# A change to a kernel

A Trainium2 kernel in Tile. Each change is traced through the code before it is run; then its result is given, and at the end why.

## The inputs

From the reference program:

~~~python
D_MODEL = 1024
BATCH = 1
SEQ = 1024
DEPTH = 2
CHUNK = 64
Q_BLOCK = 128
NORM_EPS = 1e-6
SB_HEADS = 8
SB_HEAD_DIM = 64
SB_WIDTH = SB_HEADS * SB_HEAD_DIM
POOL_WINDOWS = (2, 4, 8, 16)
POOL_GROUPS = len(POOL_WINDOWS)
POOL_WIDTH = D_MODEL - SB_WIDTH
POOL_GROUP_DIM = POOL_WIDTH // POOL_GROUPS
EVEN_IN_WIDTH = 3 * SB_WIDTH + POOL_WIDTH
EVEN_MIX_WIDTH = SB_WIDTH + POOL_WIDTH
GLA_HEADS = 4
GLA_KEY_WIDTH = D_MODEL // 2
GLA_VALUE_WIDTH = D_MODEL
GLA_KEY_DIM = GLA_KEY_WIDTH // GLA_HEADS
GLA_VALUE_DIM = GLA_VALUE_WIDTH // GLA_HEADS
GLA_GATE_RANK = 16
GLA_TAU = 16.0
ODD_IN_WIDTH = 2 * GLA_KEY_WIDTH + 2 * GLA_VALUE_WIDTH + GLA_GATE_RANK
FFN_HIDDEN = 2816
CONV_WIDTH = 3
N_EVEN = (DEPTH + 1) // 2
N_ODD = DEPTH // 2
kernel_name = "hybrid_stickbreak_pool_gla_convffn"
_drawn_inputs = setup_inputs
def setup_inputs(seed: int = 0) -> dict:
    key = jax.random.key(seed)
    ks = jax.random.split(key, 20)
    f32 = jnp.float32
    def nrm(k, shape, scale):
        return jax.random.normal(k, shape, f32) * scale
    return {
        "x": nrm(ks[0], (BATCH, SEQ, D_MODEL), 1.0),
        "mix_norm_even": 1.0 + nrm(ks[1], (N_EVEN, D_MODEL), 0.02),
        "w_in_even": nrm(ks[2], (N_EVEN, D_MODEL, EVEN_IN_WIDTH), D_MODEL ** -0.5),
        "sb_q_gain": 1.0 + nrm(ks[3], (N_EVEN, SB_HEAD_DIM), 0.02),
        "sb_k_gain": 1.0 + nrm(ks[4], (N_EVEN, SB_HEAD_DIM), 0.02),
        "pool_w": nrm(ks[5], (N_EVEN, POOL_GROUPS, POOL_GROUP_DIM, POOL_GROUP_DIM), POOL_GROUP_DIM ** -0.5),
        "pool_scale": 1.0 + nrm(ks[6], (N_EVEN, POOL_WIDTH), 0.1),
        "w_out_even": nrm(ks[7], (N_EVEN, EVEN_MIX_WIDTH, D_MODEL), EVEN_MIX_WIDTH ** -0.5),
        "mix_norm_odd": 1.0 + nrm(ks[8], (N_ODD, D_MODEL), 0.02),
        "w_in_odd": nrm(ks[9], (N_ODD, D_MODEL, ODD_IN_WIDTH), D_MODEL ** -0.5),
        "gla_w_a2": nrm(ks[10], (N_ODD, GLA_GATE_RANK, GLA_KEY_WIDTH), GLA_GATE_RANK ** -0.5),
        "gla_b_a": nrm(ks[11], (N_ODD, GLA_KEY_WIDTH), 0.01),
        "gla_o_gain": 1.0 + nrm(ks[12], (N_ODD, GLA_VALUE_DIM), 0.02),
        "w_out_odd": nrm(ks[13], (N_ODD, GLA_VALUE_WIDTH, D_MODEL), GLA_VALUE_WIDTH ** -0.5),
        "ffn_norm": 1.0 + nrm(ks[14], (DEPTH, D_MODEL), 0.02),
        "ffn_w_up": nrm(ks[15], (DEPTH, D_MODEL, 2 * FFN_HIDDEN), D_MODEL ** -0.5),
        "ffn_conv_w": nrm(ks[16], (DEPTH, CONV_WIDTH, 2 * FFN_HIDDEN), CONV_WIDTH ** -0.5),
        "ffn_conv_b": nrm(ks[17], (DEPTH, 2 * FFN_HIDDEN), 0.01),
        "ffn_w_down": nrm(ks[18], (DEPTH, FFN_HIDDEN, D_MODEL), FFN_HIDDEN ** -0.5),
    }
def setup_inputs(seed=0):
    import zlib
    import numpy as np
    out = dict(_drawn_inputs(seed))
    spreads = {}
    factors = {'mix_norm_even': 2.816,
     'sb_q_gain': 8.0,
     'sb_k_gain': 8.0,
     'mix_norm_odd': 3.473,
     'gla_b_a': 22.145,
     'gla_o_gain': 21.871,
     'ffn_norm': 2.878,
     'ffn_conv_b': 6.012}
    for name, (base, spread) in spreads.items():
        noise = np.random.default_rng([zlib.crc32(name.encode()), seed]).standard_normal(out[name].shape)
        drawn = base * np.exp(spread * noise) if base else spread * noise
        out[name] = __import__('jax').numpy.asarray(drawn.astype(out[name].dtype))
    for name, factor in factors.items():
        out[name] = (out[name] * factor).astype(out[name].dtype)
    return out
~~~

## The kernel

This version passes the check below. Parts that the changes do not touch are left out, as marked.

~~~python
import itertools
from contextlib import ExitStack
from types import SimpleNamespace
import numpy as np
import concourse.bass as bass
import concourse.tile as tile
from concourse import mybir
from concourse.masks import make_identity
from concourse._compat import with_exitstack
F32 = mybir.dt.float32
R32 = mybir.dt.float32r
AF = mybir.ActivationFunctionType
ALU = mybir.AluOpType
P = 128
T = 1024
D = 1024
KT = D // P
NT = T // P
EPS = 1e-6
MASK = 1e30
HEADS = 8
HD = 64
NPAIR = HEADS // 2
POOLG = 4
HALO = 16
GH = 4
GDK = 128
GDV = 256
RANK = 16
NCH = T // 64
TAU = 16.0
FH = 2816
FT = FH // P
FGROUP = 2
WARM = 24
C_MIXE = 0
C_FFN0 = 8
C_MIXO = 16
C_FFN1 = 24
C_QG = 32
C_KG = 33
C_PS = 34
C_BA = 38
C_OG = 42
C_CONV = 44
NPAR = C_CONV + 2 * 4 * 2 * FT
# ... lines 47 to 69 left out
):
    nc = tc.nc
    V, S, G, PE = nc.vector, nc.scalar, nc.gpsimd, nc.tensor
    PSUM = bass.MemoryType.PSUM
    ctx.enter_context(tc.manual_schedule(engines={mybir.EngineType.PE}))
    const = ctx.enter_context(tc.tile_pool(name="const", bufs=1))
    wpool = ctx.enter_context(tc.tile_pool(name="wpool", bufs=2))
    hpool = ctx.enter_context(tc.tile_pool(name="hpool", bufs=16))
    small = ctx.enter_context(tc.tile_pool(name="small", bufs=2))
    xpool = ctx.enter_context(tc.tile_pool(name="xpool", bufs=11))
    psum = ctx.enter_context(tc.tile_pool(name="psum", bufs=1, space=PSUM))
    dram = ctx.enter_context(tc.tile_pool(name="dram", bufs=1, space=bass.MemoryType.DRAM))
    def slot(dtype, name):
        return xpool.tile([P, T], dtype, tag="x", name=name)
    turns = {}
    def share_out(**uses):
        turns.clear()
        turns.update({u: itertools.cycle(b) for u, b in uses.items()})
    def bank(tag):
        return psum.tile([P, 512], F32, tag=f"bank{next(turns[tag])}", name=tag)
    share_out(lin=(0, 1), z=(2, 3), t=(4, 5), d=(6, 7))
    HALVES = [slice(0, 512), slice(512, 1024)]
    ORDER = [0, 4, 1, 5, 2, 6, 3, 7]
    split_ins = [None, None]
    def load_split(src, pool=None, tags=("whi", "wlo", "wraw"), eng=None, nb=2, raw=None, parts=None,
                   fetched=None):
        srcs = src if isinstance(src, list) else [src]
        n = sum(a.free_size() for a in srcs)
        pool = pool or wpool
        if fetched is not None:
            raw = fetched
        elif raw is None:
            raw = (pool if len(tags) > 2 else wpool).tile([P, n], F32, tag=tags[2] if len(tags) > 2 else "wraw",
                                                      name="wraw", bufs=2 if "draw" in tags else 1)
        hi = pool.tile([P, n], R32, tag=tags[0], name="whi", bufs=nb)
        lo = pool.tile([P, n], R32, tag=tags[1], name="wlo", bufs=nb)
        def fetch(cs):
            if not isinstance(src, list):
                split_ins[1] = nc.sync.dma_start(raw[:, cs], src[:, cs]).ins
                return
            c = 0
            for a in src:
                to = raw[:, c:c + a.free_size()]
                nc.sync.dma_start(to if len(a.shape) == 2 else to.rearrange("p (m k) -> p m k", k=a.shape[2]), a)
                c += a.free_size()
        def part(cs, eng=eng):
            if fetched is None:
                fetch(cs)
            split_ins[0] = S.copy(hi[:, cs], raw[:, cs]).ins
            (eng or V).tensor_tensor(lo[:, cs], raw[:, cs], hi[:, cs].bitcast(F32), op=ALU.subtract)
        if parts is not None:
            parts.extend(lambda cs=cs, e=e: part(cs, e) for cs, e in zip(HALVES, (V, eng)))
        else:
            part(slice(0, n))
        return hi, lo
    def mm3(out, w, a, first, last):
        (wh, wl), (ah, al) = w, a
        n = len(out)
        for i in range(n):
            PE.matmul(out[i], wh, ah[i], start=first, stop=False)
        for i in range(n):
            PE.matmul(out[i], wh, al[i], start=False, stop=False)
        for i in range(n):
            PE.matmul(out[i], wl, ah[i], start=False, stop=last)
    def halves(t):
        return [t[:, cs] for cs in HALVES]
    def run(*gens):
        for g in gens:
            for _ in g:
                pass
    class Filler:
        def __init__(self):
            self.gens, self.debt = [], 0.0
        def add(self, *gens):
            self.gens += gens
# ... lines 145 to 178 left out
    def primed(gen, load):
        c = next(gen)
        load()
        yield c
        yield from gen
# ... lines 184 to 186 left out
        ps = [bank(tag), bank(tag)]
# ... lines 188 to 197 left out
    def linear_h(src, h, evac, ks=None, eng=None, tag="lin"):
        w = load_split(src, eng=eng) if not isinstance(src, tuple) else src
        ks = ks or list(range(KT))
        for cs in HALVES:
            ps = bank(tag)
            for n, k in enumerate(ks):
                sl = slice(n * P, (n + 1) * P)
                mm3([ps], (w[0][:, sl], w[1][:, sl]), ([h[k][0][:, cs]], [h[k][1][:, cs]]),
                    n == 0, n == len(ks) - 1)
                yield 0.65
            evac(cs, ps)
    class Norm:
        def __init__(self, gain_col, acc_tile, sq_tile, add_eng=None):
            self.col, self.acc_tile, self.sq_tile = gain_col, acc_tile, sq_tile
            self.h, self.add_eng, self.n, self.first = [None] * KT, add_eng, 0, None
        def add(self, x, parts=None, k=None):
            k = self.n if k is None else k
            self.n += 1
            hi = hpool.tile([P, T], R32, tag="h", name="h_hi")
            lo = hpool.tile([P, T], R32, tag="h", name="h_lo")
# ... lines 218 to 231 left out
            def add_up():
                (self.add_eng or (V if self.n == KT else G)).tensor_tensor(self.acc, self.acc, sq, op=ALU.add)
# ... lines 234 to 242 left out
        def behind(self):
            st = ExitStack()
            for ins in self.last:
                st.enter_context(tc.issue_after(ins))
            return st
        def stats(self, tag):
            st = bank(tag)
            for j in range(NT):
                PE.matmul(st[:, 2 * j:2 * j + 2], self.acc[:, j * P:(j + 1) * P], ones[:, 0:2],
                          start=True, stop=True, skip_group_check=True)
            rt = small.tile([P, NT], F32, tag="rt", name="rt")
            S.activation(rt, st[:, 0:2 * NT].rearrange("p (j c) -> p j c", c=2)[:, :, 0],
                         AF.Sqrt, scale=1.0 / D, bias=epsc)
            V.reciprocal(rstd_tok, rt)
            self.dg = self.sq_tile()
            V.tensor_tensor(self.dg.rearrange("p (j m) -> p j m", m=P),
                            ident.unsqueeze(1).to_broadcast([P, NT, P]),
                            rstd_tok.unsqueeze(2).to_broadcast([P, NT, P]), op=ALU.mult)
        def spread(self, tags):
            for cs in HALVES:
                bc = bank(next(tags))
                PE.matmul(bc, ones, self.dg[:, cs], start=True, stop=True)
                S.copy(rstd_bc[:, cs], bc)
    class NormBlocks(Norm):
        def __init__(self, layer, gain_col, acc_tile, sq_tile):
            Norm.__init__(self, gain_col, acc_tile, sq_tile)
            self.layer, self.n = layer, 0
            self.b11, self.b12, self.b21, self.b22 = [], [], [], []
        def block(self, src, g=None):
            t = hpool.tile([P, T], R32, tag="h", name="blk")
            hi, lo = t[:, 0:512], t[:, 512:T]
            a = S.activation(hi, src, AF.Copy, scale=g)
            b = V.scalar_tensor_tensor(lo, src, g, hi.bitcast(F32), op0=ALU.mult, op1=ALU.subtract)
            self.last = a.ins, b.ins
            return t
        def add(self, m, x):
            xs[m] = dram.tile([P, T], F32, tag=f"xs{self.layer}_{m}", name="xs")
# ... lines 280 to 301 left out
    prm = const.tile([P, NPAR], F32, name="prm")
    nc.sync.dma_start(prm[:, 0:C_CONV], par[:, 0:C_CONV])
    cntc = const.tile([P, 4, 16], F32, name="cntc")
    ident = const.tile([P, P], F32, name="ident")
    make_identity(nc, ident)
    ones = const.tile([P, P], F32, name="ones")
    G.memset(ones, 1.0)
    warm = bank("d")
    for _ in range(WARM):
        PE.matmul(warm[:, 0:P], ones, ones, start=True, stop=True, skip_group_check=True)
    epsc = const.tile([P, 1], F32, name="epsc")
    G.memset(epsc, EPS)
    ind2 = const.tile([P, 2], F32, name="ind2")
# ... lines 315 to 317 left out
    rstd_bc = const.tile([P, T], F32, name="rstd_bc")
    rstd_tok = const.tile([P, NT], F32, name="rstd_tok")
    nbig = const.tile([P, P], R32, name="nbig")
    later = const.tile([P, P], R32, name="later")
    def pcol(c):
        return prm[:, c:c + 1]
    ev = ExitStack()
    ep = ev.enter_context(tc.tile_pool(name="even", bufs=2, reuse_waits="tile"))
    def etile(tag, dtype=F32, n=T, bufs=2):
        return ep.tile([P, n], dtype, tag=tag, name=tag, bufs=bufs)
# ... lines 328 to 353 left out
    def value_weights(half):
        return [load_split(wv[half, c], ep if half == 0 else None, ("ath", "atl") if half == 0 else ("whi", "wlo"))
                for c in range(2)]
# ... lines 357 to 382 left out
    def load(name, src, **kw):
        loaded[name] = load_split(src, **kw)
    def qk_prep(p, start=None, then=None):
        if start is not None:
            qg = slot(F32, "qg")
        else:
            pair = qd, kd = [[dram.tile([P, T], F32, tag=f"{n}{p}_{i}", name=n) for i in range(2)] for n in "qk"]
        sc = small.tile([P, 2, NT, 2], F32, tag="sc", name="sc")
        sqs = {}
        def square(i, cs, ps):
            sqs[i, cs.start] = sq = etile("sq", F32, 512, 2)
            S.activation(sq, ps, AF.Square)
        def stats(i):
            st = bank("t" if start is None else "d")
            for j in range(NT):
                sq = sqs[i, 512 * (j // 4)]
                PE.matmul(st[:, 2 * j:2 * j + 2], sq[:, (j % 4) * P:(j % 4 + 1) * P], ind2,
                          start=True, stop=True, skip_group_check=True)
            rb = rstd_tok.unsqueeze(2).to_broadcast([P, NT, 2])
            V.tensor_tensor(sc[:, i], st[:, 0:16].rearrange("p (j c) -> p j c", c=2), rb, op=ALU.mult)
            V.tensor_tensor(sc[:, i], sc[:, i], rb, op=ALU.mult)
        def q_evac(cs, ps):
            g = pcol(C_QG)
            if start is not None:
                S.activation(qg[:, cs], ps, AF.Copy, scale=g)
                square(0, cs, ps)
                return
            t = etile("hq", R32, T, 1)
            S.activation(t[:, 0:512], ps, AF.Copy, scale=g)
            V.scalar_tensor_tensor(t[:, 512:T], ps, g, t[:, 0:512].bitcast(F32), op0=ALU.mult, op1=ALU.subtract)
            square(0, cs, ps)
            for i in range(2):
                nc.sync.dma_start(qd[i][:, cs], t[:, HALVES[i]].bitcast(F32))
        kg = etile("kg", F32, T, 1)
        def k_evac(cs, ps):
            S.activation(kg[:, cs], ps, AF.Copy, scale=pcol(C_KG))
            square(1, cs, ps)
# ... lines 420 to 443 left out
        qsc = small.tile([P, 2, NT * 2], F32, tag="qsc", name="qsc", bufs=3)
# ... lines 445 to 454 left out
        for _ in range(W3):
# ... lines 456 to 525 left out
    def pool_out(g, late=False):
        ob = o_b[g]
        gh, gl = load_split(poolw[g], ep, ("gh", "gl"), nb=1, fetched=praw[g])
        if late:
            ph, pl = (hpool.tile([P, T], R32, tag="h", name=n) for n in ("ph", "pl"))
        else:
            ph, pl = (wpool.tile([P, T], R32, tag=t, name=n) for t, n in (("whi", "ph"), ("wlo", "pl")))
        S.copy(ph, ob)
        V.tensor_sub(pl, ob, ph.bitcast(F32))
        for _ in range(W4):
# ... lines 536 to 541 left out
        if not late:
            o_d[g] = dram.tile([P, T], F32, tag=f"ob{g}", name="ob")
# ... lines 544 to 546 left out
    first, last = [5, 6, 0, 1, 2, 7], [4, 3]
    def out_w(m):
        return [woe[m][:, P:6 * P], wol[0][:, m * P:(m + 1) * P]]
    def split_h(k):
        if k - NPAIR in o_d:
            return load_split(o_d[k - NPAIR], hpool, ("h", "h"), nb=16, eng=G)
        src = o_a[k] if k < NPAIR else o_b[k - NPAIR]
        mh = hpool.tile([P, T], R32, tag="h", name="mh")
        ml = hpool.tile([P, T], R32, tag="h", name="ml")
        S.copy(mh, src)
        V.tensor_sub(ml, src, mh.bitcast(F32))
        return mh, ml
# ... lines 559 to 592 left out
    def out_tile(m, w, both=False):
        x[m] = slot(F32, "x")
        nc.sync.dma_start(x[m], xT[m * P:(m + 1) * P, :])
        for css in [HALVES] if both else [[cs] for cs in HALVES]:
            pss = [bank("lin") for _ in css]
            for n, k in enumerate((0, 7, 6, 1, 2, 5)):
                sl = slice(first.index(k) * P, (first.index(k) + 1) * P)
                mm3(pss, (w[0][:, sl], w[1][:, sl]), [[t[:, cs] for cs in css] for t in mix[k]], n == 0, n == 5)
                yield 0.65 * len(css)
            for cs, ps in zip(css, pss):
                V.tensor_tensor(x[m][:, cs], x[m][:, cs], ps, op=ALU.add)
# ... lines 604 to 638 left out
    def weights(u):
        n, pt, z, first_ = u.n, u.pt, u.z, u.above is None
        if not first_:
            V.tensor_copy(pt[:, n:n + 1], u.above.pt[:, 0:1])
        pr = pt[:, 0:n][:, ::-1]
        V.tensor_tensor_scan(pr, pr, z[:, ::-1], 1.0 if first_ else u.above.pt[:, 0:1],
                             op0=ALU.mult, op1=ALU.bypass)
        u.bt = etile("bt", F32, 512, 2)
        V.tensor_tensor(u.bt[:, 0:n], z, pt[:, 1:n + 1], op=ALU.mult)
    def transpose(u):
# ... lines 649 to 652 left out
        at = u.grp["at"]
        if u.c not in at:
            at[u.c] = (ep.tile([P, 4, 256], R32, tag="ath", name="ath"),
                       ep.tile([P, 4, 256], R32, tag="atl", name="atl"))
# ... lines 657 to 661 left out
    def outputs(grp):
        p, a, g, at = grp["p"], grp["a"], grp["g"], grp["at"]
# ... lines 664 to 673 left out
        vl = small.tile([P, 256], F32, tag="ov", name="ov", bufs=1)
# ... lines 675 to 687 left out
        for cs, ps in zip(HALVES, pss[0:2]):
            q_evac(cs, ps)
        for cs, ps in zip(HALVES, pss[2:4]):
# ... lines 691 to 708 left out
    def pool_pair(g, then):
        return [(pool_in(g, lambda: load(("x", g - 1), wxb[g - 1], eng=G)), 10.4), (pool_in(g - 1, then), 10.4)]
    seg = {
        (0, 0): [(prep1, 21.0)],
        (0, 1): pool_pair(3, lambda: load(("q", 2), wqk[2], eng=G)),
        (1, 0): [(pool_out(3), 1.3), (qk_prep(2), 26.0)],
        (1, 1): [(pool_out(2), 1.3), (values(1), 20.7)],
        (2, 0): [(qk_prep(3, then=lambda: load(("x", 1), wxb[1], eng=G)), 26.0)],
        (2, 1): pool_pair(1, lambda: load("o", out_w(0))),
        (3, 0): [(out_first(), 59.6)],
        (3, 1): [],
    }
    RATES = [0.915, 0.656, 0.822, 0.93, 0.975, 0.8, 0.743]
    F1, F2 = 0.442, 0.5
    FIX = 0
# ... lines 724 to 729 left out
    LAG = 2
    N = len(units)
    for s in range(-LAG, N):
        rate = 0.0
        if s + LAG < N:
            u = units[s + LAG]
            if (u.p, u.a) != cur:
                if (u.p, u.a) != (3, 1):
                    todo = seg[u.p, u.a]
                    if cur is not None:
                        fl.drain([g for g, _ in todo])
                        fl.add(*(g for g, _ in todo))
# ... lines 742 to 758 left out
        fl.fill(rate * F2)
        if done is not None:
            outputs(done)
        fl.fill(rate * (1 - F1 - F2))
    w_last = load_split(out_w(KT - 1), ep, ("qs", "kh"))
    fl.drain()
    outputs(pend)
# ... lines 766 to 768 left out
    xs = [None] * KT
    norm = NormBlocks(0, C_FFN0, lambda: slot(F32, "nacc"), lambda: slot(F32, "nsq"))
    ws = [load_split([woe[:, :, 0:P].rearrange("m p k -> p m k")]), load_split(wol[1])]
    ev.close()
    added = {}
    def add_tiles(ws, acts, tags, ms):
        n = len(ws)
        pss = {m: [bank(next(tags)), bank(next(tags))] for m in ms}
        for i, cs in enumerate(HALVES):
            for m in ms:
                sl = slice(m * P, (m + 1) * P)
                for k in range(n):
                    mm3([pss[m][i]], (ws[k][0][:, sl], ws[k][1][:, sl]),
                        ([acts[k][0][:, cs]], [acts[k][1][:, cs]]), k == 0, k == n - 1)
                added[m] = V.tensor_tensor(x[m][:, cs], x[m][:, cs], pss[m][i], op=ALU.add).ins
    def accumulate(ws, acts, tags, after=None):
        for m in range(KT):
            add_tiles(ws, acts, tags, [m])
            if after is not None:
                after(m)
    def winograd(up, nm, wt, us, tm):
        T0, T1 = HALVES
        def ut(name, n=T, dtype=R32):
            return up.tile([P, n], dtype, name=name, tag=name)
        raw_g, s12, s34 = (ut(n, T, F32) for n in ("raw_g", "s12", "s34"))
        s12h, s12l, s34h, s34l, a22 = (ut(n) for n in ("s12h", "s12l", "s34h", "s34l", "a22"))
        A, raws = {}, {}
        def load_g(i):
            nc.sync.dma_start(raw_g, wt(i)[1])
        def load_a(i):
            raws[i] = wpool.tile([P, T], F32, tag="wraw", name="wraw", bufs=1)
            nc.sync.dma_start(raws[i], wt(i)[0])
        def load_s4(i):
            nc.sync.dma_start(s34[:, T1], wt(i)[0][:, T1])
        loads = (load_g, load_a, load_s4)
        def sums(i):
            V.tensor_tensor(s12[:, T0], raw_g[:, T0], raw_g[:, T1], op=ALU.add)
            V.tensor_tensor(s12[:, T1], raws[i][:, T0], s12[:, T0], op=ALU.subtract)
            G.dma_start(s34[:, T1], s12[:, T1], accum_op=ALU.add)
            V.tensor_tensor(s34[:, T0], raws[i][:, T0], raw_g[:, T0], op=ALU.subtract)
        def split_a11(i, to=None):
            A[i] = to or [wpool.tile([P, T], R32, tag=n, name=n) for n in ("whi", "wlo")]
            split(*A[i], raws[i])
        def split(hi, lo, src):
            S.copy(hi, src)
            V.tensor_sub(lo, src, hi.bitcast(F32))
        def split_s12():
            split(s12h, s12l, s12)
        def split_s34():
            split(s34h, s34l, s34)
        def split_a22():
            split(a22[:, T0], a22[:, T1], raw_g[:, T1])
        def prod(a, rt, ps, first=True):
            for k in range(4):
                sl = slice(k * P, (k + 1) * P)
                (wh, wl), (ah, al) = (a[0][:, sl], a[1][:, sl]), (rt[k][:, T0], rt[k][:, T1])
                for n, (w, m) in enumerate(((wh, ah), (wh, al), (wl, ah))):
                    PE.matmul(ps, w, m, start=first and k == 0 and n == 0, stop=k == 3 and n == 2,
                              skip_group_check=True)
        ngain = small.tile([P, 4], F32, tag="ngain", name="ngain", bufs=1)
        S.activation(ngain, prm[:, nm.col + 4:nm.col + 8], AF.Copy, scale=-1.0)
        rhs = {n: [None] * 4 for n in ("T1", "T2", "T3", "T4")}
        def rblock(n, k):
            if n == "T4" and k < 3:
                t = slot(R32, "T4")
            elif n == "T1":
                t = hpool.tile([P, T], R32, tag="h", name="blk")
            else:
                t = ut(f"{n}_{k}")
            src = {"T1": x[k][:, T0], "T3": x[k][:, T1], "T2": x[k + 4][:, T1], "T4": x[k + 4][:, T0]}[n]
            split(t[:, T0], t[:, T1], src)
            rhs[n][k] = t
        def rsums(k):
            lo_, hi_, g, ng = x[k], x[k + 4], pcol(nm.col + k + 4), ngain[:, k:k + 1]
            V.tensor_tensor(lo_[:, T0], lo_[:, T1], lo_[:, T0], op=ALU.subtract)
            V.scalar_tensor_tensor(lo_[:, T1], hi_[:, T1], g, lo_[:, T1], op0=ALU.mult, op1=ALU.subtract)
            V.scalar_tensor_tensor(hi_[:, T1], hi_[:, T1], ng, lo_[:, T0], op0=ALU.mult, op1=ALU.add)
            V.scalar_tensor_tensor(hi_[:, T0], hi_[:, T0], g, hi_[:, T1], op0=ALU.mult, op1=ALU.add)
        def scaled(dst, cs):
            V.tensor_tensor(dst, dst, rstd_bc[:, cs], op=ALU.mult)
        class Pair:
            def __init__(self, i):
                self.i = i
                tmp, self.ua, self.ug = tm[0], us[2 * i % 3], us[(2 * i + 1) % 3]
                self.p1, self.u2, self.u3 = tmp[:, T0], tmp[:, T1], tmp[:, T0]
                self.A, self.B, self.C, self.D = (bank(t) for t in ("lin", "z", "t", "d"))
            def P1(self):
                self.ah, self.al = A.pop(self.i)
                prod((self.ah, self.al), nm.b11, self.A)
                S.copy(self.p1, self.A)
            def P5(self):
                prod((s12h[:, T0], s12l[:, T0]), rhs["T1"], self.B)
            def P6(self):
                prod((s12h[:, T1], s12l[:, T1]), rhs["T2"], self.A, False)
                S.copy(self.u2, self.A)
            def P2(self):
                prod((self.ah[:, T1], self.al[:, T1]), nm.b21, self.C)
                V.tensor_tensor(self.ua[:, T0], self.p1, self.C, op=ALU.add)
            def P7(self):
                prod((s34h[:, T0], s34l[:, T0]), rhs["T3"], self.A, False)
                S.copy(self.u3, self.A)
                V.tensor_tensor(self.ug[:, T1], self.u3, self.B, op=ALU.add)
            def P4(self):
                prod((a22[:, T0], a22[:, T1]), rhs["T4"], self.D)
            def D21(self):
                V.tensor_tensor(self.ug[:, T0], self.u3, self.D, op=ALU.add)
            def P3(self):
                prod((s34h[:, T1], s34l[:, T1]), nm.b22, self.B, False)
                V.tensor_tensor(self.ua[:, T1], self.u2, self.B, op=ALU.add)
        return SimpleNamespace(**{n: v for n, v in locals().items() if n in WNAMES.split()})
    WNAMES = 'load_g load_a load_s4 sums split split_a11 split_a22 split_s12 split_s34 rblock rsums scaled Pair raw_g s12 s34 s12h s12l s34h s34l a22'
    def ffn(layer, nm, after, ow, mixt, onward=None):
        ev = ExitStack()
        up = ev.enter_context(tc.tile_pool(name=f"up{layer}", bufs=1, reuse_waits="tile"))
        T0, T1 = HALVES
        def raw_a(i):
            raw = wpool.tile([P, T], F32, tag="wraw", name="wraw", bufs=1)
            nc.sync.dma_start(raw, wup[layer, i])
            hi = wpool.tile([P, T], R32, tag="whi", name="whi")
            lo = wpool.tile([P, T], R32, tag="wlo", name="wlo")
            S.copy(hi, raw)
            V.tensor_sub(lo, raw, hi.bitcast(F32))
            return raw, hi, lo
        us, tm = [], []
        w = winograd(up, nm, lambda i: (wup[layer, i], wup[layer, FT + i]), us, tm)
        sums, split, split_a11, split_a22 = w.sums, w.split, w.split_a11, w.split_a22
        split_s12, split_s34, load_g, load_a, load_s4 = w.split_s12, w.split_s34, w.load_g, w.load_a, w.load_s4
        rblock, rsums, scaled, Pair = w.rblock, w.rsums, w.scaled, w.Pair
        s12, s34, s12h, s12l, s34h, s34l = w.s12, w.s34, w.s12h, w.s12l, w.s34h, w.s34l
        loads = (load_g, load_a, load_s4)
        def conv(m, u, c):
            b = C_CONV + (layer * 2 * FT + m) * 4
            S.activation(c, u, AF.Identity, scale=pcol(b + 2), bias=pcol(b + 3))
            V.scalar_tensor_tensor(c[:, 1:], u[:, :T - 1], pcol(b + 1), c[:, 1:],
                                   op0=ALU.mult, op1=ALU.add)
            V.scalar_tensor_tensor(c[:, 2:], u[:, :T - 2], pcol(b), c[:, 2:],
                                   op0=ALU.mult, op1=ALU.add)
        AHEAD = 3
        first = []
        for i, hl, raw, tag in ((0, (s12h, s12l), s12, "lin"), (FT, (s34h, s34l), s34, "z")):
            nc.sync.dma_start(raw, wup[layer, i])
            split(*hl, raw)
            first.append((hl, [bank(tag), bank(tag)]))
        def plain_tile(w, ps, n):
            k = ORDER[n]
            rt = (nm.b11[k], nm.b12[k]) if k < 4 else (nm.b21[k - 4], nm.b22[k - 4])
            sl = slice(k * P, (k + 1) * P)
            mm3(ps, (w[0][:, sl], w[1][:, sl]), ([t[:, T0] for t in rt], [t[:, T1] for t in rt]),
                n == 0, n == KT - 1)
        def first_tile(n):
            for w, ps in first:
                plain_tile(w, ps, n)
        def plain(i, tags, amid=None):
            w, ps = raw_a(i)[1:], [bank(t) for t in tags]
            for n in range(KT):
                plain_tile(w, ps, n)
                if n == 4 and amid is not None:
                    amid()
            return ps
        otags = itertools.cycle("td")
        add_tiles(ow, mixt, otags, ORDER[:AHEAD])
        for n, m in enumerate(ORDER):
            if n >= AHEAD:
                add_tiles(ow, mixt, otags, [m])
            nm.add(m, x[m])
            if n >= AHEAD:
                first_tile(n - AHEAD)
        for k in range(4):
            rsums(k)
            for n in ("T4", "T2", "T3"):
                rblock(n, k)
        for n in range(KT - AHEAD, KT):
            first_tile(n)
        nm.stats("t")
        ps = plain(1, "td", lambda: nm.spread(iter("dt")))
        def evacuate(ps):
            us.append(slot(F32, "u"))
            for cs, b in zip(HALVES, ps):
                V.tensor_tensor(us[-1][:, cs], b, rstd_bc[:, cs], op=ALU.mult)
        for b in [b for _, b in first] + [ps]:
            evacuate(b)
        ps = plain(FT + 1, ("lin", "z"))
        for k in range(4):
            rblock("T1", k)
        for ld in loads:
            ld(2)
        with nm.behind():
            split_a22()
            sums(2)
            split_a11(2)
            split_s12()
            split_s34()
        tm.append(slot(F32, "tm"))
        even = slot(F32, "even")
        cs_ = [slot(F32, "c") for _ in range(3)]
        blocks = []
        ready = []
        def first_down():
            raw = wpool.tile([P, T], F32, tag="wraw", name="wraw", bufs=1)
            for j, t in enumerate((w.raw_g, s12, s34, raw)):
                nc.sync.dma_start(t[:, T0], wdn[layer, 2 * j][:, T0])
                nc.sync.dma_start(t[:, T1], blocks[j]["B11"])
                ready.append((split_block(t[:, T0]), split_block(t[:, T1])))
        for i in range(FT):
            nx = i + 1 < FT
            ca, cg = cs_[2 * i % 3], cs_[(2 * i + 1) % 3]
            if i == 0:
                ua, ug = us[0], us[1]
            elif i == 1:
                ua, ug = us[2], us[0]
                for cs, b in zip(HALVES, ps):
                    V.tensor_tensor(ug[:, cs], b, rstd_bc[:, cs], op=ALU.mult)
            else:
                further = i + 2 < FT
                if i == 2:
                    p = Pair(i)
                    p.P1()
                ua, ug = p.ua, p.ug
                if not nx:
                    first_down()
                p.P5()
                if nx:
                    sums(i + 1)
                    split_a11(i + 1)
                if further:
                    load_a(i + 2)
                p.P6()
                if nx:
                    split_s12()
                p.P2()
                scaled(ua[:, T0], T0)
                p.P7()
                scaled(ug[:, T1], T1)
                p.P4()
                p.D21()
                if nx:
                    split_a22()
                if further:
                    load_g(i + 2)
                scaled(ug[:, T0], T0)
                q, p = p, None
                if nx:
                    p = Pair(i + 1)
                    p.P1()
                q.P3()
                if nx:
                    split_s34()
                if further:
                    load_s4(i + 2)
                scaled(ua[:, T1], T1)
# ... lines 1019 to 1024 left out
            if i % 2 == 0:
                V.tensor_tensor(even, ca, cg, op=ALU.mult)
                V.tensor_tensor(ca[:, T0], even[:, T1], even[:, T0], op=ALU.subtract)
                b11, t1 = (dram.tile([P, 512], F32, tag=f"{n}{layer}_{i}", name=n) for n in ("b11", "t1"))
                nc.sync.dma_start(b11, even[:, T0])
                nc.sync.dma_start(t1, ca[:, T0])
                blocks.append({"B11": b11, "T1": t1})
            else:
                V.tensor_tensor(ca, ca, cg, op=ALU.mult)
# ... lines 1034 to 1037 left out
                b2, t43, t2 = (dram.tile([P, n], F32, tag=f"{s}{layer}_{i}", name=s)
# ... lines 1039 to 1045 left out
    def split_block(src):
        t = hpool.tile([P, T], R32, tag="h", name="blk")
        a = S.copy(t[:, 0:512], src)
        b = V.tensor_sub(t[:, 512:T], src, t[:, 0:512].bitcast(F32))
        latest[:] = a.ins, b.ins
        return t
    latest = []
    def behind_latest():
        st = ExitStack()
        for ins in latest:
            st.enter_context(tc.issue_after(ins))
        return st
    def down(layer, blocks, ready, after, onward):
        ev = ExitStack()
        ev.enter_context(tc.manual_schedule(engines={mybir.EngineType.SP}))
        dn = ev.enter_context(tc.tile_pool(name=f"dn{layer}", bufs=4, reuse_waits="tile"))
        T0, T1 = HALVES
        NJ = FT // 2
        w = [(wdn[layer, 2 * j], wdn[layer, 2 * j + 1]) for j in range(NJ)]
        def fetched(tag, src, bufs=4):
            t = dn.tile([P, 544 if tag == "rb" else 512], F32, tag=tag, name=tag, bufs=bufs)[:, 0:src.free_size()]
            nc.sync.dma_start(t, src)
            return t
# ... lines 1069 to 1090 left out
        def prep(n, j):
            if n == "P1" and j < len(ready):
                return ready[j]
            rb = fetched("rb", blocks[j][right[n]])
            if n == "P1":
                load_a11(j)
            return split_block(left(n, j)), split_block(rb)
        def load_a11(j):
            a11[j] = fetched("ra", w[j][0][:, T0], bufs=NJ)
        def load_x(m):
            x[m] = slot(F32, "x")
            nc.sync.dma_start(x[m], xs[m])
        bs = [[bank(t) for t in ("lin", "z", "t", "d")] for _ in range(2)]
        def step(n, j, wa, banks, first):
            wt, at = wa
            ah, al = at[:, T0], at[:, T1]
            for r, ps in enumerate(banks):
                wh, wl = (wt[:, c + r * P:c + (r + 1) * P] for c in (0, 512))
                for i, (l, m) in enumerate(((wh, ah), (wh, al), (wl, ah))):
                    PE.matmul(ps, l, m, start=first and j == 0 and i == 0, stop=j == NJ - 1 and i == 2,
                              skip_group_check=True)
        def add(m, cs, ps, op=ALU.add):
            V.tensor_tensor(x[m][:, cs], x[m][:, cs], ps, op=op)
        b21 = []
        def last_right(js):
            raw = hpool.tile([P, T], R32, tag="h", name="b21").bitcast(F32)
            for cs, j in zip(HALVES, js):
                nc.sync.dma_start(raw[:, cs], blocks[j]["B21"])
            def later():
                for cs, j in zip(HALVES, js):
                    hi = dn.tile([P, 512], R32, tag="ra", name="b21h", bufs=NJ)
                    lo = dn.tile([P, 512], R32, tag="rs", name="b21l", bufs=NJ)
                    S.copy(hi, raw[:, cs])
                    V.tensor_sub(lo, raw[:, cs], hi.bitcast(F32))
                    b21.append((hi, lo))
            return later
        odd = wdn[layer].rearrange("(f two) p k -> two p f k", two=2)[1]
        def last_left(r):
            big = (hpool, ("wraw", "h", "h"), (1, 16, 16)) if r == KT // 2 - 1 else (wpool, ("wraw", "whi", "wlo"), (1, 2, 2))
            raws = []
            for k0, k1, (pool, tags, nb) in ((0, KT, big), (KT, NJ, (dn, ("r3", "r3h", "r3l"), (1, 2, 2)))):
                raw = (wpool if tags[0] == "wraw" else pool).tile([P, (k1 - k0) * P], F32, tag=tags[0], name=tags[0], bufs=1)
                nc.sync.dma_start(raw.rearrange("p (f k) -> p f k", k=P), odd[:, k0:k1, r * P:(r + 1) * P])
                raws.append((raw, pool, tags, nb))
            def later():
                parts = []
                for raw, pool, tags, nb in raws:
                    n = raw.free_size()
                    hi, lo = (pool.tile([P, n], R32, tag=t, name=t, bufs=b) for t, b in zip(tags[1:], nb[1:]))
                    S.copy(hi, raw)
                    V.tensor_sub(lo, raw, hi.bitcast(F32))
                    parts += [(hi[:, sl], lo[:, sl]) for sl in (slice(k * P, (k + 1) * P) for k in range(n // P))]
                rows[r] = parts
            return later
        LEAD = 3
# ... lines 1146 to 1152 left out
        ROWS, LATER = [("P5", 6), ("P3", 1)], [("P6", 6), ("P3", 10)]
        for i, (n, j) in enumerate(order):
            if i + LEAD < len(order):
                ops[order[i + LEAD]] = prep(*order[i + LEAD])
            if n == "P1" and 2 <= j < 10:
                load_a11(j - 2) if j < 6 else load_x(j - 6)
            if n == "P5" and j < 4:
                load_x(half + j)
            if (n, j) in LATER:
                with behind_latest():
                    due.pop(0)()
            if (n, j) in ROWS:
                due.append(last_left(ROWS.index((n, j))))
            k = NJ * (n == "P4") + j - 2
            if n in ("P7", "P4") and k % 2 == 0 and 0 <= k < NJ + 5:
                if k > 3:
                    with behind_latest():
                        due.pop(0)()
                if k < NJ + 1:
                    due.append(last_right(range(k, min(k + 2, NJ))))
            banks = bs[bank_of[n]]
            step(n, j, ops.pop((n, j)), banks, n in ("P1", "P5", "P4"))
            if j < NJ - 1:
                continue
            for r, ps in enumerate(banks):
                if n == "P1":
                    add(r, T0, ps)
# ... lines 1180 to 1189 left out
        if onward is not None:
            raws = [fetched("rb", wok[0][:, cs]) for cs in HALVES]
            kw = []
            for t in raws:
                hi, lo = (dn.tile([P, 512], R32, tag="rw", name="kw", bufs=4) for _ in range(2))
# ... lines 1195 to 1198 left out
        for r in range(half):
# ... lines 1200 to 1209 left out
            after(r)
            if onward is not None and 0 < r < half - 1:
                next(keys_)
                next(keys_)
        if onward is not None:
            with norm.behind():
                n = wov0.shape[2]
                for c in range(2):
                    hi, lo = (wpool.tile([P, n], R32, tag=t, name=t) for t in ("whi", "wlo"))
# ... lines 1219 to 1231 left out
    def onward(kw):
        ps = [bank("lin"), bank("lin")]
        for n, k in enumerate((4, 5, 6, 7, 0, 1, 2, 3)):
            mm3(ps, kw[k], (halves(norm.h[k][0]), halves(norm.h[k][1])), n == 0, n == KT - 1)
            yield 1.3
        late.append(lambda: [V.tensor_tensor(k32s[0][:, cs], p, rstd_bc[:, cs], op=ALU.mult)
                             for cs, p in zip(HALVES, ps)])
# ... lines 1239 to 1241 left out
    op = ev.enter_context(tc.tile_pool(name="odd", bufs=1, reuse_waits="tile"))
    h = norm.h
    def t32(name, shape=(P, T)):
        return op.tile(list(shape), F32, tag="t32", name=name, bufs=3)
    alow = op.tile([P, T], R32, name="alow")
    w2s = op.tile([P, GH * GDK], R32, name="w2s")
    gate, qhl, vhl, sr = {}, {}, {}, {}
    atok = small.tile([P, NT, RANK], F32, tag="atok", name="atok", bufs=1)
    def k_proj(hd, **kw):
        k32 = k32s[hd] = t32("k32")
        yield from linear(wok[hd], h, lambda cs, ps: V.tensor_tensor(
            k32[:, cs], ps, rstd_bc[:, cs], op=ALU.mult), "lin", **kw)
    def q_proj(hd):
        q32 = slot(F32, "q32")
        yield from linear(woq[hd], h, lambda cs, ps: V.scalar_tensor_tensor(
            q32[:, cs], ps, GDK ** -0.5, rstd_bc[:, cs], op0=ALU.mult, op1=ALU.mult), "z")
        qh = op.tile([P, T], R32, tag="qh", name="qh")
        ql = op.tile([P, T], R32, tag="ql", name="ql")
        S.copy(qh, q32)
        V.tensor_sub(ql, q32, qh.bitcast(F32))
        qhl[hd] = (qh, ql)
    def r_proj(hd, f):
        r32 = slot(F32, "r32")
        yield from linear(wor[2 * hd + f], h, lambda cs, ps: V.tensor_tensor(
            r32[:, cs], ps, rstd_bc[:, cs], op=ALU.mult), ("lin", "z")[f])
        S.activation(r32, r32, AF.Silu)
        sr[hd, f] = r32
    def r_proj_h(hd, f):
        r32 = sr[hd, f] = slot(F32, "r32")
        def evac(cs, ps):
            V.tensor_tensor(r32[:, cs], ps, rstd_bc[:, cs], op=ALU.mult)
            S.activation(r32[:, cs], r32[:, cs], AF.Silu)
        yield from linear_h(wor[2 * hd + f], h, evac, tag="z")
    def v_proj(hd, wt=None):
        n = GDV + (RANK if hd == 0 else 0)
        wt = wt or [load_split(wov[hd - 1][c]) for c in range(2)]
        vh = [op.tile([P, 4, GDV], R32, tag="vm", name="vh", bufs=4) for _ in range(2)]
        vl = [op.tile([P, 4, GDV], R32, tag="vm", name="vl", bufs=4) for _ in range(2)]
        vhl[hd] = (vh, vl)
        for j in range(NT):
            ps = bank("td"[j % 2] if hd == 0 else "tz"[j % 2])
            ts_ = slice(j * P, (j + 1) * P)
            for k in range(KT):
                wh, wl = wt[k // 4]
                sl = slice((k % 4) * n, (k % 4 + 1) * n)
                PE.matmul(ps[:, 0:n], h[k][0][:, ts_], wh[:, sl], start=k == 0, stop=False)
                PE.matmul(ps[:, 0:n], h[k][0][:, ts_], wl[:, sl], start=False, stop=False)
                PE.matmul(ps[:, 0:n], h[k][1][:, ts_], wh[:, sl], start=False, stop=k == KT - 1)
            yield 2.6
            rs = rstd_tok[:, j:j + 1]
            dh, dl = vh[j // 4][:, j % 4], vl[j // 4][:, j % 4]
            S.activation(dh, ps[:, 0:GDV], AF.Copy, scale=rs)
            V.scalar_tensor_tensor(dl, ps[:, 0:GDV], rs, dh.bitcast(F32), op0=ALU.mult, op1=ALU.subtract)
            if hd == 0:
                S.activation(atok[:, j], ps[:, GDV:n], AF.Copy, scale=rs)
    def gate_inputs():
# ... lines 1298 to 1307 left out
        yield None
        for jh, cs in enumerate(HALVES):
            tp = bank("td"[jh])
            for jj in range(4):
                PE.transpose(tp[0:RANK, jj * P:(jj + 1) * P], atok[:, 4 * jh + jj], ident)
# ... lines 1313 to 1315 left out
    def gates(hd):
        ba = pcol(C_BA + hd)
        l1, l2 = t32("l1"), t32("l2")
        for i, cs in enumerate(HALVES):
            gp = bank("lin")
            PE.matmul(gp, w2s[:, hd * GDK:(hd + 1) * GDK], alow[:, cs], start=True, stop=True)
# ... lines 1322 to 1328 left out
        dec = small.tile([P, NCH], F32, tag="dec", name="dec")
# ... lines 1330 to 1339 left out
    def keys(hd):
        k32, (e, _) = k32s[hd], gate[hd]
        V.tensor_tensor(k32, k32, e, op=ALU.mult)
        kdh = op.tile([P, NT, GDK], R32, tag="kdh", name="kdh")
        kdl = op.tile([P, NT, GDK], R32, tag="kdl", name="kdl")
        for jh in range(2):
            tp = bank("td"[jh])
            for jj in range(4):
                j = 4 * jh + jj
                PE.transpose(tp[:, jj * P:(jj + 1) * P], k32[:, j * P:(j + 1) * P], ident)
            dh = kdh[:, 4 * jh:4 * jh + 4].rearrange("p j d -> p (j d)")
            dl = kdl[:, 4 * jh:4 * jh + 4].rearrange("p j d -> p (j d)")
            S.copy(dh, tp)
            V.tensor_sub(dl, tp, dh.bitcast(F32))
        return kdh, kdl
    def recur(hd, kd, fl, us):
# ... lines 1356 to 1358 left out
        ss = small.tile([P, NT], F32, tag="ss", name="ss")
        st_prev = None
        todo = None
        def read(j, sh, sl_):
            po = bank("t")
            ts_ = slice(j * P, (j + 1) * P)
            shf, slf = sh.rearrange("p a d -> p (a d)"), sl_.rearrange("p a d -> p (a d)")
            PE.matmul(po, qh[:, ts_], shf, start=True, stop=False)
            PE.matmul(po, ql[:, ts_], shf, start=False, stop=False)
            PE.matmul(po, qh[:, ts_], slf, start=False, stop=True)
            oj = oraw[j // 4][:, j % 4]
            S.copy(oj[0:64], po[0:64, 0:GDV])
            S.copy(oj[64:128], po[64:128, GDV:512])
            jk = small.tile([P, GDV], F32, tag="ov", name="junk", bufs=1)
            S.activation(jk, oj, AF.Square, accum_out=ss[:, j:j + 1])
        for j in range(NT):
            sh = op.tile([P, 2, GDV], R32, tag="sh", name="sh", bufs=2)
            sl_ = op.tile([P, 2, GDV], R32, tag="sl", name="sl", bufs=2)
            for half in range(2):
# ... lines 1378 to 1384 left out
                st = op.tile([P, GDV], F32, tag="state", name="state", bufs=2)
# ... lines 1386 to 1392 left out
            fl.fill(us / NT / 2)
            if todo is not None:
                read(*todo)
            todo = (j, sh, sl_)
# ... lines 1397 to 1400 left out
    def gated(hd, oraw, ss, pool=None, tag="vm", nb=4):
# ... lines 1402 to 1410 left out
        for f in range(2):
            mixt.append([(pool or op).tile([P, T], R32, tag=tag, name=n, bufs=nb) for n in ("mh", "ml")])
        for jh, cs in enumerate(HALVES):
            yield mixt
            tps = [bank("t"), bank("d")]
# ... lines 1416 to 1424 left out
    def out_weights(hd):
        return [load_split(woo[2 * hd]), load_split(woo[2 * hd + 1], op, ("dhi", "dlo"), nb=1)]
    k32s[0] = t32("k32")
    v = v_proj(0, ahead)
    next(v)
    norm.stats("z")
    next(v)
    next(v)
    norm.spread(itertools.repeat("z"))
    for e in late:
        e()
# ... lines 1436 to 1439 left out
    for _ in range(3):
        next(q)
    run(g)
    for _ in range(3):
# ... lines 1444 to 1447 left out
    for _ in range(4):
# ... lines 1449 to 1452 left out
    for hd in range(GH):
# ... lines 1454 to 1456 left out
        if hd < GH - 1:
# ... lines 1458 to 1465 left out
            run(g)
            ow = out_weights(hd)
            gt = gates(hd + 1)
            next(gt)
            run(q)
            def scans(m):
                if m == 2:
                    with tc.issue_after(added[m]):
                        run(gt)
            accumulate(ow, mixt, itertools.cycle(("t", "d", "lin", "z")), scans)
            kd = keys(hd + 1)
            run(v_proj(hd + 1))
        else:
            r = r_proj_h(hd, 1)
            for _ in range(KT + 1):
                next(r)
            g = gated(hd, oraw, ss, hpool, "h", 16)
            mixt = next(g)
            next(g)
            run(r, g)
            ow = [load_split(woo[2 * hd]), load_split(woo[2 * hd + 1])]
    ev.close()
    nnorm = NormBlocks(1, C_FFN1, lambda: slot(F32, "nacc"), lambda: slot(F32, "nsq"))
    ffn(1, nnorm, lambda m: [nc.sync.dma_start(yT[m * P:(m + 1) * P, cs], x[m][:, cs]) for cs in HALVES],
        ow, mixt)
def _tiles(w):
    k, m = w.shape
    return np.ascontiguousarray(
        w.reshape(k // P, P, m // P, P).transpose(2, 1, 0, 3).reshape(m // P, P, k))
def _vtiles(w):
    k, m = w.shape
    return np.ascontiguousarray(
        w.reshape(2, 4, P, m // 256, 256).transpose(3, 0, 2, 1, 4).reshape(m // 256, 2, P, 1024))
def _cols(v):
    return v.reshape(-1, P).T
def kernel(**inputs):
# ... lines 1502 to 1508 left out
    par = np.concatenate(
        [
            _cols(a["mix_norm_even"][0]), _cols(a["ffn_norm"][0]),
            _cols(a["mix_norm_odd"][0]), _cols(a["ffn_norm"][1]),
            np.tile(a["sb_q_gain"][0], 2)[:, None], np.tile(a["sb_k_gain"][0], 2)[:, None],
# ... lines 1514 to 1522 left out
    arrays = {
# ... lines 1524 to 1528 left out
        "wa2": a["gla_w_a2"][0],
        "woo": a["w_out_odd"][0].reshape(-1, P, D),
        "wup": np.stack([_tiles(w) for w in a["ffn_w_up"]]),
        "wdn": a["ffn_w_down"].reshape(2, FT, P, D),
# ... lines 1533 to 1535 left out
    args = [nc.dram_tensor(k, v.shape, _mybir.dt.from_np(v.dtype), kind="ExternalInput").ap()
            for k, v in arrays.items()]
    out = nc.dram_tensor("out_yT", (D, T), _mybir.dt.from_np(np.dtype("float32")), kind="ExternalOutput").ap()
    with _tile.TileContext(nc, schedule_with_timeline_sim=True) as tc:
        trunk_kernel(tc, *args, out)
    r = _run(nc, [arrays], core_ids=[0])
    return np.ascontiguousarray(r.results[0]["out_yT"].T)[None]
~~~

## The check

Each version is built for the chip and then run in the instruction-level simulator with its race detector on. The run must end, and the outputs must be finite and agree with the reference within bounds. A version can fail by a data race, a semaphore race, a deadlock, NaN or inf, wrong values, a read of memory that it has not written, or a refusal by the build. The simulator fills memory that was never written with NaN and refuses most reads of bytes that still belong to an earlier tile. Tile gives a tile its slot at its first write; tiles of one tag take their slots in the order in which the code first writes them, while other ready work may be reordered; a deadlock over slots is found when the kernel is built.

## Change 1, to the kernel above

~~~diff
--- before.py
+++ after.py
@@ -907,7 +907,6 @@
         first = []
         for i, hl, raw, tag in ((0, (s12h, s12l), s12, "lin"), (FT, (s34h, s34l), s34, "z")):
             nc.sync.dma_start(raw, wup[layer, i])
-            split(*hl, raw)
             first.append((hl, [bank(tag), bank(tag)]))
         def plain_tile(w, ps, n):
             k = ORDER[n]
@@ -918,15 +917,18 @@
         def first_tile(n):
             for w, ps in first:
                 plain_tile(w, ps, n)
-        def plain(i, tags, amid=None):
+        def plain(i, tags, amid={}):
             w, ps = raw_a(i)[1:], [bank(t) for t in tags]
             for n in range(KT):
                 plain_tile(w, ps, n)
-                if n == 4 and amid is not None:
-                    amid()
+                if n in amid:
+                    amid[n]()
             return ps
         otags = itertools.cycle("td")
         add_tiles(ow, mixt, otags, ORDER[:AHEAD])
+        with tc.issue_after(added[ORDER[1]]):
+            for (hl, _), raw in zip(first, (s12, s34)):
+                split(*hl, raw)
         for n, m in enumerate(ORDER):
             if n >= AHEAD:
                 add_tiles(ow, mixt, otags, [m])
@@ -939,8 +941,7 @@
                 rblock(n, k)
         for n in range(KT - AHEAD, KT):
             first_tile(n)
-        nm.stats("t")
-        ps = plain(1, "td", lambda: nm.spread(iter("dt")))
+        ps = plain(1, "td", {1: lambda: nm.stats("t"), 4: lambda: nm.spread(iter("dt"))})
         def evacuate(ps):
             us.append(slot(F32, "u"))
             for cs, b in zip(HALVES, ps):
@@ -1476,6 +1477,7 @@
             kd = keys(hd + 1)
             run(v_proj(hd + 1))
         else:
+            ow = [load_split(woo[2 * hd])]
             r = r_proj_h(hd, 1)
             for _ in range(KT + 1):
                 next(r)
@@ -1483,7 +1485,7 @@
             mixt = next(g)
             next(g)
             run(r, g)
-            ow = [load_split(woo[2 * hd]), load_split(woo[2 * hd + 1])]
+            ow.append(load_split(woo[2 * hd + 1]))
     ev.close()
     nnorm = NormBlocks(1, C_FFN1, lambda: slot(F32, "nacc"), lambda: slot(F32, "nsq"))
     ffn(1, nnorm, lambda m: [nc.sync.dma_start(yT[m * P:(m + 1) * P, cs], x[m][:, cs]) for cs in HALVES],
~~~

### Trace

1. The diff, hunk by hunk.
- Hunk 1: `split(*hl, raw)` leaves the `first` loop. Touches s12, s34, s12h/l, s34h/l (pool `up`).
- Hunk 2: `plain` takes a dict `amid`. The two splits are traced after `add_tiles(ow, mixt, otags, ORDER[:AHEAD])`, under `tc.issue_after(added[ORDER[1]])`.
- Hunk 3: `nm.stats("t")` moves into `plain(1, "td", ...)` at n = 1, after `ps` has taken its banks. Touches the PSUM tags of "t" and "d", rstd_tok, rstd_bc.
- Hunks 4 and 5: the load of `woo[2 * hd]` for the last head moves in front of `r_proj_h(hd, 1)`. Touches wpool tags wraw (1 slot), whi and wlo (2 slots each).

2. Hunks 1 and 2, data. `nc.sync.dma_start(raw, wup[layer, i])` still writes s12 and s34 in the `first` loop. `zip(first, (s12, s34))` pairs (s12h, s12l) with s12 and (s34h, s34l) with s34, as the loop tuple did. The first reader is `first_tile(0)` at n = 3, traced after the splits. The next writer of s12 and s34 is `load_s4(2)` and `sums(2)`, much later. Every read has its writer in front of it.

3. Hunk 2, the ordering edge. `added[4]` is written in `add_tiles` for ms = [0, 4, 1], last with the half-1 add of m = 4, a VectorE instruction. The edge binds only the two `V.tensor_sub`. That add needs ow, mixt, x[4] and its bank, none of which needs a split, so no cycle forms. `amid={}` is never mutated; `plain(FT + 1, ("lin", "z"))` finds no key.

4. Bank rotation in `ffn`. Each tag has two physical banks of one slot each: `psum` has `bufs=1`, and `bank` gives the tile the tag `bank{next(turns[tag])}`. The printed table is t = (4, 5), d = (6, 7). Write ta, tb, da, db in the order met on entry. `otags = cycle("td")` gives each m one "t" and one "d": 8 calls each, so the cycle is back at ta and da after the ORDER loop. `NormBlocks.add` is partly left out, and a later `share_out` could stand in omitted lines; none is printed.

5. The old order from there. `nm.stats("t")` took ta and its last reader, the Sqrt activation, came at once. `plain(1, "td")` took tb and da and held them until `evacuate(ps)`. `nm.spread(iter("dt"))` at n = 4 took db, then ta. So the four banks were tb, da (held), and db, ta (short use). The spread used exactly the two banks that the running tile did not hold.

6. The new order. `plain(1, "td", ...)` runs `[bank(t) for t in tags]` first: ps = [ta, da]. n = 0: `mm3` writes ta and da with start, so both tiles have their slots. n = 1: `nm.stats("t")` calls `bank("t")`, gets tb, writes `st[:, 0:16]`; tb is free once the add of m = 7 has read it. n = 4: `nm.spread(iter("dt"))`: half 0 calls `bank("d")`, gets db, free. Half 1 calls `bank("t")`: third "t" call since step 4, the cycle of two returns ta. If `add` shifted the phase, the result holds all the same: ps[0] and the second `bc` are two "t" calls apart, so they carry the same tag.

7. Can the second `bc` get the single slot of ta? It is first written by `PE.matmul(bc, ones, self.dg[:, cs], start=True, stop=True)`. The slot belongs to ps[0] until all its accessors are done. These are the matmuls of `plain_tile` for n = 5, 6, 7 and the read in `evacuate`: `V.tensor_tensor(us[-1][:, cs], b, rstd_bc[:, cs], op=ALU.mult)` with cs = half 0.

8. The data edges alone. That read needs `rstd_bc[:, 0:512]`, which comes from the first `bc` on db, and the slot `us[2]` of tag "x". It does not itself need half 1. A scheduler free to reorder PE could run n = 5..7 before the second spread matmul. But the tiles of tag "x" are first written in code order, and `us[0]`, `us[1]` are first written from half 0 as well, so that path alone would not close a cycle.

9. The engine order. The kernel opens with `ctx.enter_context(tc.manual_schedule(engines={mybir.EngineType.PE}))`, which by its name holds PE to the traced order; the interleaving with `Filler`, `yield` costs and `amid` is built on that. The Trainium skill does not say what this call does, so that reading is an inference from the code. The Trainium skill, PSUM — Partial Sum Buffer, states that matmuls start and complete in program order. With the traced order, the second spread matmul stands in front of the 18 matmuls of n = 5, 6, 7, nine of which write ps[0]. The cycle: spread matmul waits for ta's release; the release waits for `evacuate` of ps[0]; that read waits for the n = 7 matmul; the n = 7 matmul stands behind the spread matmul on PE. Nothing printed breaks it. It arises in `ffn(0, ...)` already and on every schedule, and slot deadlocks are found at build.

10. `stats` in mid-group. tb is a different bank from ta and da, so its `start=True` clears no bits of the open groups. `self.acc` is complete, since all eight `nm.add` calls precede it. rstd_tok and `self.dg` are written at n = 1, before `spread` reads `dg` at n = 4. This part is sound.

11. Hunks 4 and 5, hd = 3. whi sequence: ow[0] takes one slot and is held until `add_tiles` in `ffn(1, ...)`. `r_proj_h(3, 1)` calls `linear_h`, whose `load_split(wor[7])` takes the other slot; it is released after the last matmul of half 1 in `run(r, g)`. `ow.append(load_split(woo[7]))` then takes that slot. Two live at most on the printed lines, against `nb=2`. wraw is released after each copy and subtract. What holds whi just before this branch, and whether `gated` takes one, is in omitted lines. `ow` keeps the order woo[6], woo[7] against mixt[0], mixt[1]. No new space.

12. Weighing. Steps 2, 3, 10 and 11 close on printed lines. Steps 6 to 9 give one fault: moving `stats` behind the `bank` calls of `plain` turns the "t" rotation so that `spread` asks for the one-slot bank that ps[0] is still accumulating in. It is met while the kernel is built, before any value or race could show. The doubt left is whether PE may be reordered despite the manual schedule, in which case the run would pass. The forecast is a deadlock over the slot of that bank.

Verdict before the run: it deadlocks (chance of passing: 10 in 100).

### Result

The version deadlocked.

~~~text
DeadlockException: Deadlock detected!
Tile blk_4896 (needed by I-4897, InstTensorCopy from kernel.py::813) is waiting for a slot of tag 'h' of pool 'hpool' (bufs=16); all of that tag's slots are held by blk_4438, blk_4441, blk_4449, blk_4452, blk_4460, blk_4463, blk_4488, blk_4491, blk_4527, blk_4530, blk_4567, blk_4570, blk_4606, blk_4609, blk_4645, blk_4648.
Tile wraw_4947 (needed by I-4948, InstDMACopy from kernel.py::800) is waiting for a slot of tag 'wraw' (without tag= or offset=, a tile's tag is its name) of pool 'wpool' (bufs=1); all of that tag's slots are held by wraw_4909.
Tile t_4810 (needed by I-4811, InstMatmult from kernel.py::264) is waiting for a slot of tag 'bank4' of pool 'psum' (bufs=1); all of that tag's slots are held by t_4761.
Tile whi_4918 (needed by I-4920, InstTensorCopy from kernel.py::813) is waiting for a slot of tag 'whi' (without tag= or offset=, a tile's tag is its name) of pool 'wpool' (bufs=2); all of that tag's slots are held by whi_4757, whi_4842.
If the tiles on a line above must be live at the same time, raise bufs= for their tag or give some of them another tag.
  line 1541, in kernel: with _tile.TileContext(nc, schedule_with_timeline_sim=True) as tc:
~~~

## Trying a fix

Steps 6 to 9 found it: t_4810, first written by the spread matmul I-4811 at line 264, waits for bank4, held by t_4761, which is ps[0] of plain(1). The queues for h, wraw and whi follow from it. Taking the stats bank ahead of ps restores the rotation.

~~~diff
--- before.py
+++ after.py
@@ -247,5 +247,5 @@
             return st
         def stats(self, tag):
-            st = bank(tag)
+            st = bank(tag) if isinstance(tag, str) else tag
             for j in range(NT):
                 PE.matmul(st[:, 2 * j:2 * j + 2], self.acc[:, j * P:(j + 1) * P], ones[:, 0:2],
@@ -942,5 +942,6 @@
         for n in range(KT - AHEAD, KT):
             first_tile(n)
-        ps = plain(1, "td", {1: lambda: nm.stats("t"), 4: lambda: nm.spread(iter("dt"))})
+        st_bank = bank("t")
+        ps = plain(1, "td", {1: lambda: nm.stats(st_bank), 4: lambda: nm.spread(iter("dt"))})
         def evacuate(ps):
             us.append(slot(F32, "u"))
~~~

The stats tile takes the first t bank and ps[0] the second; the second spread tile returns to the stats bank, which the Sqrt read frees without needing evacuate. The stats matmuls still stand at n = 1, and all four banks differ while in use. What remains is a fault in layer 1 that the build had not reached, such as the earlier woo load against the two whi slots, or a stats override in left-out lines. Both look unlikely. Chance of passing: 88 in 100.

The patched version passed the check.

The run confirms the cause and the new order of the "t" banks; the patched version was not run on a chip. The patch cures the fault for the check and keeps every part of the change, with `stats` still at n = 1 and no added wait. The forecast's two remaining risks, one resting on left-out lines, did not show. The moved `woo` load and the splits under `tc.issue_after` passed only together with the rest, so neither is proven alone.

## Why change 1 failed

By Tile's rule and the build's message, a tile gets a slot only when every accessor of the holder is done. With PE held to the written order, a PE instruction must therefore not wait for a slot whose release needs matmuls that stand behind it. Before the change, `nm.stats("t")` stood in front of `plain`, so the second spread tile fell on the bank of stats, which the Sqrt activation had already read.

On a chip. The build stops while the instructions are being ordered, so no program exists and nothing reaches a chip.

The trace in hindsight. Steps 6 and 7 decided it, with step 9 closing the cycle; the 8 calls of each tag and the 18 matmuls, nine of them into `ps[0]`, hold. Step 9 inferred from its name what `manual_schedule` does, and the deadlocked spread matmul supports that reading. Step 4 left open which bank comes first; the message fits a "t" cycle that is back at its first bank. Step 11 rested partly on left-out lines. The patched version keeps that move and passed, which agrees with the step without testing the move alone.

To carry over. When a call that takes a bank from a rotating tag is moved across another allocation of that tag, recount the rotation by hand. On an engine that is held to the written order, check that no first write waits for a slot whose release needs an instruction behind it on that engine. A matmul in the middle of an accumulation group that asks for the single-slot bank of that group is one such case.
